# A change to a kernel

A Trainium2 kernel in raw Bass. Each change is traced through the code before it is run; then its result is given, and at the end why.

## The inputs

From the reference program:

~~~python
D_MODEL = 1024
BATCH = 1
SEQ = 1024
DEPTH = 1
CHUNK = 64
Q_BLOCK = 128
HEAD_DIM = 64
A_HEADS = 4
A_VDIM = 2 * HEAD_DIM
B_HEADS = 8
B_LEFT_CHUNKS = 8
B_BAND = (B_LEFT_CHUNKS + 1) * CHUNK
B_REL_CLIP = 128
C_HEADS = 8
T5_BUCKETS = 32
T5_MAX_DIST = 2048
N_BRANCH = 3
A_QK_W = A_HEADS * 2 * HEAD_DIM
A_V_W = A_HEADS * A_VDIM
B_W = B_HEADS * HEAD_DIM
C_W = C_HEADS * HEAD_DIM
IN_WIDTH = 2 * A_QK_W + A_V_W + 3 * B_W + 3 * C_W + C_HEADS + N_BRANCH * D_MODEL
D_FF = -(-8 * D_MODEL // (3 * 256)) * 256
RMS_EPS = 1e-6
NEG_INF = -1e30
kernel_name = "hybrid_gated_diff_band_forget_block"
_drawn_inputs = setup_inputs
def setup_inputs(seed: int = 0) -> dict:
    key = jax.random.key(seed)
    ks = jax.random.split(key, 20)
    f32 = jnp.float32
    nrm = lambda k, shape, s: jax.random.normal(k, shape, f32) * s
    return {
        "x": nrm(ks[0], (BATCH, SEQ, D_MODEL), 1.0),
        "norm_mix_g": 1.0 + nrm(ks[1], (DEPTH, D_MODEL), 0.05),
        "w_in": nrm(ks[2], (DEPTH, D_MODEL, IN_WIDTH), D_MODEL ** -0.5),
        "b_forget": jax.random.uniform(ks[3], (DEPTH, C_HEADS), f32, 2.0, 6.0),
        "diff_lambda": nrm(ks[4], (DEPTH, 4, HEAD_DIM), 0.1),
        "diff_subln_g": 1.0 + nrm(ks[5], (DEPTH, A_VDIM), 0.05),
        "t5_table": nrm(ks[6], (T5_BUCKETS, A_HEADS), 0.5),
        "b_rel_table": nrm(ks[7], (DEPTH, B_REL_CLIP + CHUNK, B_HEADS), 0.5),
        "w_br_a": nrm(ks[8], (DEPTH, A_V_W, D_MODEL), A_V_W ** -0.5),
        "w_br_b": nrm(ks[9], (DEPTH, B_W, D_MODEL), B_W ** -0.5),
        "w_br_c": nrm(ks[10], (DEPTH, C_W, D_MODEL), C_W ** -0.5),
        "w_out": nrm(ks[11], (DEPTH, D_MODEL, D_MODEL), D_MODEL ** -0.5),
        "norm_ffn_g": 1.0 + nrm(ks[12], (DEPTH, D_MODEL), 0.05),
        "w_gate_up": nrm(ks[13], (DEPTH, D_MODEL, 2 * D_FF), D_MODEL ** -0.5),
        "w_down": nrm(ks[14], (DEPTH, D_FF, D_MODEL), D_FF ** -0.5),
        "final_norm_g": 1.0 + nrm(ks[15], (D_MODEL,), 0.05),
    }
def setup_inputs(seed=0):
    import zlib
    import numpy as np
    out = dict(_drawn_inputs(seed))
    spreads = {}
    factors = {'diff_lambda': 50.801}
    for name, (base, spread) in spreads.items():
        noise = np.random.default_rng([zlib.crc32(name.encode()), seed]).standard_normal(out[name].shape)
        drawn = base * np.exp(spread * noise) if base else spread * noise
        out[name] = __import__('jax').numpy.asarray(drawn.astype(out[name].dtype))
    for name, factor in factors.items():
        out[name] = (out[name] * factor).astype(out[name].dtype)
    return out
~~~

## The kernel

This version passes the check below. Parts that the changes do not touch are left out, as marked.

~~~python
import math
from contextlib import ExitStack
import numpy as np
import concourse.bass as bass
from concourse import mybir
F32 = mybir.dt.float32
F32R = mybir.dt.float32r
ALU = mybir.AluOpType
ACT = mybir.ActivationFunctionType
AX = mybir.AxisListType
P = 128
D = 1024
# ... lines 13 to 15 left out
HALF = 512
# ... lines 17 to 33 left out
UNITS = 12
UPB = UNITS // N_BRANCH
STEPS = 16
GROUPS = 8
BAND_TILES = 5
A_SPAN = T
B_SPAN = BAND_TILES * P
A_VEC = A_SPAN + P - 1
B_VEC = B_SPAN + P - 1
EARLY_UNITS = 2
def place_of(branch, s):
    if branch == 0:
        return divmod(s, 2)
    return 2 * (s // 4) + s % 2, s % 4 // 2
def tiles_of(branch, i):
    if branch == 1:
        first = max(0, i - BAND_TILES + 1)
        return first, i + 1 - first
    return 0, i + 1
def chunks_of(branch, i):
    n = tiles_of(branch, i)[1]
    return [n] if n <= 4 else [(n + 1) // 2, n // 2]
def turns_of(branch):
    return [s for s in range(STEPS) if branch > 0 or s % 2 == 1]
def chunks_through(branch, s):
    return sum(len(chunks_of(branch, place_of(branch, x)[0])) for x in turns_of(branch) if x <= s)
def halves_of(n):
    return (1, n * P) if n <= 4 else (2, n * P // 2)
UNIT_CHUNKS = [chunks_through(b, STEPS - 1) for b in range(N_BRANCH)]
UNIT_OUTS = 8
assert all(c % 2 == 0 for c in UNIT_CHUNKS)
V_CHUNKS = 2
PIECE_K = 2
# ... lines 67 to 75 stand in the diff
assert PIECES_BEFORE + sum(PIECES_AT) == 6 * GROUP_PIECES
def counts(b, it, du):
    unit = UPB * b + du + 2 * it
    local = du + 2 * it
    chunks = sum(UNIT_CHUNKS[:b]) * UPB + UNIT_CHUNKS[b] * local
    return dict(unit=unit, local=local, step=STEPS * unit, chunks=chunks, outs=UNIT_OUTS * unit,
                banks=chunks + V_CHUNKS * unit)
def build(nc, x, norm_mix_g, w_in, b_forget, diff_lambda, diff_subln_g, t5_table, b_rel_table,
          w_br_a, w_br_b, w_br_c, w_out, norm_ffn_g, w_gate_up, w_down, final_norm_g,
          t5_onehot, rel_onehot, out):
    scratch = dict(
        vec_a=nc.dram_tensor("vec_a_scratch", (A_HEADS, A_VEC), F32, kind="Internal").ap(),
        vec_b=nc.dram_tensor("vec_b_scratch", (B_HEADS, B_VEC), F32, kind="Internal").ap(),
        bias_a=nc.dram_tensor("bias_a_scratch", (P, A_HEADS, A_VEC), F32, kind="Internal").ap(),
        bias_b=nc.dram_tensor("bias_b_scratch", (P, B_HEADS, B_VEC), F32, kind="Internal").ap(),
        neg_c=nc.dram_tensor("neg_c_scratch", (C_HEADS, T), F32, kind="Internal").ap(),
        heads_a=nc.dram_tensor("heads_a_scratch", (T, BR_W), F32, kind="Internal").ap(),
        heads_bc=nc.dram_tensor("heads_bc_scratch", (N_BRANCH - 1, UPB, P, T), F32, kind="Internal").ap(),
    )
    x_tiles = x[0].rearrange("(t p) d -> p t d", p=P)
    w_in_k = w_in[0].rearrange("(k p) n -> p k n", p=P)
    with ExitStack() as whole:
        sb = lambda name, shape, dt=F32: whole.enter_context(nc.sbuf_tensor(name, shape, dt))
        keep = dict(
            ident_r=sb("ident_r", [P, P], F32R),
            c_col=sb("c_col", [P, TT * C_HEADS]), neg_lam=sb("neg_lam", [P, 1]),
            gain_mix=sb("gain_mix", [P, KT]), gain_sub=sb("gain_sub", [P, 1]),
            gain_ffn=sb("gain_ffn", [P, KT]),
            h_hi=sb("h_hi", [P, KT, T], F32R), h_lo=sb("h_lo", [P, KT, T], F32R),
            bias=sb("bias", [P, 2, 2, T]),
            gate_first=sb("gate_first", [P, T]),
            w_raw=sb("w_raw", [P, 2, KT, P]),
            w_hi=sb("w_hi", [P, 2, KT, P], F32R), w_lo=sb("w_lo", [P, 2, KT, P], F32R),
        )
        keep["heads_stored"] = whole.enter_context(nc.semaphore("heads_stored"))
        ps = whole.enter_context(nc.psum_tensor("ps", [P, 8 * HALF], F32))
        block_norm(nc, ps, keep, scratch, x_tiles, norm_mix_g, w_in_k, b_forget, diff_lambda,
                   diff_subln_g, t5_table, b_rel_table, norm_ffn_g, t5_onehot, rel_onehot)
        block_attention(nc, ps, keep, scratch, w_in_k, w_br_b)
        with ExitStack() as late:
            merged = late.enter_context(nc.sbuf_tensor("merged", [P, KT * T], F32))
            keep["act_hi"] = late.enter_context(nc.sbuf_tensor("act_hi", [P, BR_K, T], F32R))
            keep["act_lo"] = late.enter_context(nc.sbuf_tensor("act_lo", [P, BR_K, T], F32R))
            block_merge(nc, ps, keep, scratch, merged, w_in_k, (w_br_a, w_br_b, w_br_c), w_out)
            block_ffn(nc, ps, keep, merged, x_tiles, w_out, w_gate_up, w_down, final_norm_g, out)
def bank(ps, n, width=HALF, rows=P):
    return ps[0:rows, n * HALF:n * HALF + width]
# ... lines 123 to 126 left out
def block_norm(nc, ps, keep, scratch, x_tiles, norm_mix_g, w_in_k, b_forget, diff_lambda, diff_subln_g,
               t5_table, b_rel_table, norm_ffn_g, t5_onehot, rel_onehot):
    h_hi, h_lo = keep["h_hi"], keep["h_lo"]
    with ExitStack() as ctx:
        sb = lambda name, shape, dt=F32: ctx.enter_context(nc.sbuf_tensor(name, shape, dt))
        sem = lambda name: ctx.enter_context(nc.semaphore(name))
# ... lines 133 to 198 left out
        def _(act):
# ... lines 200 to 217 left out
            for g in range(2 * KT):
                half, k = divmod(g, KT)
                act.wait_ge(turned, g + 1)
                nc.scalar.activation(h_hi[:, k, half * HALF:(half + 1) * HALF], bank(ps, g % 4), ACT.Copy,
                                     scale=keep["gain_mix"][:, k:k + 1]).then_inc(h_hi_done, 1)
# ... lines 223 to 227 left out
            for half in range(2):
                act.wait_ge(logit, half + 1)
                nc.scalar.activation(z[:, half * HALF:(half + 1) * HALF], bank(ps, 4 + half, rows=C_HEADS), ACT.Identity,
# ... lines 231 to 236 left out
        def _(dve):
# ... lines 238 to 242 left out
            for n, (lo, hi) in enumerate(a_cuts):
                dve.wait_ge(vec_ready, n + 1)
                nc.vector.tensor_copy(t5_vec[:, lo:hi], bank(ps, n, hi - lo, A_HEADS)).then_inc(vec_out, 1)
            for n, (lo, hi) in enumerate(b_cuts):
                dve.wait_ge(vec_ready, len(a_cuts) + n + 1)
                nc.vector.tensor_copy(rel_vec[:, lo:hi], bank(ps, 4 + n, hi - lo, B_HEADS)).then_inc(vec_out, 1)
# ... lines 249 to 251 left out
            for j in range(2):
                nc.vector.tensor_tensor_reduce(
                    out=lam_prod[:, j, :], in0=lam_in[:, 2 * j * HD:(2 * j + 1) * HD],
                    in1=lam_in[:, (2 * j + 1) * HD:(2 * j + 2) * HD], scale=1.0, scalar=0.0,
# ... lines 256 to 268 left out
            for g in range(2 * KT):
# ... lines 270 to 272 left out
                nc.vector.scalar_tensor_tensor(out=h_lo[part], in0=bank(ps, g % 4), scalar=keep["gain_mix"][:, k:k + 1],
# ... lines 274 to 286 left out
            nc.vector.tensor_copy(keep["c_col"][:, :], bank(ps, 6, TT * C_HEADS)).then_inc(c_out, 1)
        @block.tensor
        def _(pe):
            pe.wait_ge(tables_loaded, 96)
            for n, (lo, hi) in enumerate(a_cuts):
                nc.tensor.matmul(bank(ps, n, hi - lo, A_HEADS), t5[:, :], t5_hot[:, lo:hi], start=True, stop=True).then_inc(vec_ready, 1)
            for n, (lo, hi) in enumerate(b_cuts):
                nc.tensor.matmul(bank(ps, 4 + n, hi - lo, B_HEADS), rel[:, 0, :], rel_hot[:, 0, lo:hi], start=True, stop=False)
                nc.tensor.matmul(bank(ps, 4 + n, hi - lo, B_HEADS), rel[0:REL_ROWS - P, 1, :], rel_hot[0:REL_ROWS - P, 1, lo:hi],
# ... lines 296 to 298 left out
            for half in range(2):
                for k in range(KT):
# ... lines 301 to 304 left out
                    for j in range(4):
                        last = nc.tensor.transpose(bank(ps, g % 4)[:, j * P:(j + 1) * P],
# ... lines 307 to 310 left out
                for k in range(KT):
                    pe.wait_ge(h_lo_done, half * KT + k + 1)
                    last = three_passes(nc, bank(ps, 4 + half, rows=C_HEADS), wf_hi[:, k, :], wf_lo[:, k, :],
# ... lines 314 to 316 left out
            for half in range(2):
                cols = slice(half * HALF, (half + 1) * HALF)
                for k in range(KT):
                    three_passes(nc, bank(ps, half), keep["w_hi"][:, 0, k, :], keep["w_lo"][:, 0, k, :],
                                 h_hi[:, k, cols], h_lo[:, k, cols], k == 0, k == KT - 1)
            pe.wait_ge(cum_done, 1)
            for i in range(TT):
                last = nc.tensor.transpose(ps[:, 6 * HALF + i * C_HEADS:6 * HALF + (i + 1) * C_HEADS],
                                           cum[:, i * P:(i + 1) * P], ident[0:C_HEADS, 0:C_HEADS])
            last.then_inc(c_turned, 1)
def newton_rstd(nc, link, rstd, mean, root, inv, tmp):
    link(nc.vector.reciprocal(inv, root))
    link(nc.vector.tensor_tensor(tmp, inv, inv, ALU.mult))
    link(nc.vector.tensor_tensor(tmp, tmp, mean, ALU.mult))
    link(nc.vector.tensor_scalar(tmp, tmp, -0.5, 1.5, ALU.mult, ALU.add))
    link(nc.vector.tensor_tensor(rstd, inv, tmp, ALU.mult))
def block_attention(nc, ps, keep, scratch, w_in_k, w_br_b):
    h_hi, h_lo, ident = keep["h_hi"], keep["h_lo"], keep["ident_r"][:, :].bitcast(F32)
    with ExitStack() as ctx:
        sb = lambda name, shape, dt=F32: ctx.enter_context(nc.sbuf_tensor(name, shape, dt))
        sem = lambda name: ctx.enter_context(nc.semaphore(name))
        q_st = sb("q_stack", [P, 2, 2, T], F32R)
        k_st = sb("k_stack", [P, 2, 4, T], F32R)
        v_st = sb("v_split", [P, 2, TT, 2 * P], F32R)
        v_fm = keep["gate_first"]
        bias = keep["bias"]
        w_raw, w_hi, w_lo = keep["w_raw"], keep["w_hi"], keep["w_lo"]
        with ExitStack() as first:
            sa = lambda name, shape, dt=F32: first.enter_context(nc.sbuf_tensor(name, shape, dt))
            probs_a = sa("probs_a", [P, 4, T])
            pta_hi, pta_lo = sa("probs_ta_hi", [P, 4, HALF], F32R), sa("probs_ta_lo", [P, 4, HALF], F32R)
        probs_bc = sb("probs_bc", [P, 3, T])
        ptb_hi, ptb_lo = sb("probs_tb_hi", [P, 2, TT, 2 * P], F32R), sb("probs_tb_lo", [P, 2, TT, 2 * P], F32R)
        heads = sb("heads_out", [P, T])
# ... lines 351 to 357 stand in the diff
        proj_ready, proj_hi, proj_out = sem("proj_ready"), sem("proj_hi"), sem("proj_out")
        k_shifted = sem("k_shifted")
        bias_loaded = [sem("bias_loaded0"), sem("bias_loaded1")]
        bias_cut, bias_masked = sem("bias_cut"), sem("bias_masked")
        scores_ready, scores_read, shift_ready = sem("scores_ready"), sem("scores_read"), sem("shift_ready")
        scores_seen = sem("scores_seen")
        probs_ready, rinv_ready, ratio_ready, mixed = sem("probs_ready"), sem("rinv_ready"), sem("ratio_ready"), sem("maps_mixed")
        scaled = sem("probs_scaled")
        turned, turned_hi, turned_out = sem("chunk_turned"), sem("chunk_hi"), sem("chunk_out")
        pv_chunk, pv_group, o_low_ready, o_out = sem("pv_chunk"), sem("pv_group"), sem("o_low_ready"), sem("o_out")
        heads_loaded = sem("first_heads_loaded")
        mask_made, causal_done = sem("mask_made"), sem("causal_done")
        heads_stored = keep["heads_stored"]
        scores = [ps[:, m * 2 * HALF:(m + 1) * 2 * HALF] for m in range(2)]
        def scores_view(s, n):
            pieces, width = halves_of(n)
            return scores[s % 2].rearrange("p (h c) -> p h c", h=2)[:, 0:pieces, 0:width]
        def row_view(row, n):
            return row.rearrange("p (h c) -> p h c", h=halves_of(n)[0])
        def probs_of(b, s):
            return probs_a[:, s % 4, :] if b == 0 else probs_bc[:, s % 3, :]
        turn_bank = [bank(ps, 4), bank(ps, 5)]
        pv_bank = bank(ps, 7)
# ... lines 381 to 387 stand in the diff
            i = 2 * (g // 2)
            first = tiles_of(b, i)[0]
            return first, i + 2 - first
        def turned_place(pt, b, i, m, tile, size):
            at = tiles_of(b, i)[0] + tile - keys_of(b, 2 * (i // 2))[0]
            return pt[:, m, at:at + size, (i % 2) * P:(i % 2 + 1) * P]
        PART = [1, 0, 2]
        LAST_SLAB = 3 * UNITS - 1
        block = ctx.enter_context(nc.Block())
        @block.sync
        def _(sp):
            def load_slab(w):
                unit, j = divmod(w, 3)
                b, u = divmod(unit, UPB)
                col = b * BR_COLS + PART[j] * BR_W + u * P
                sp.wait_ge(w_split, w - 1)
                sp.dma_start(w_raw[:, w % 2, :, :], w_in_k[:, :, col:col + P]).then_inc(w_loaded[w % 2], 16)
            def load_bias(unit):
                b, u = divmod(unit, UPB)
                dst = bias[:, unit % 2, :, :]
                if b == 0:
                    src = bass.AP(scratch["bias_a"].tensor, u * A_VEC + P - 1, [[A_HEADS * A_VEC - 1, P], [0, 2], [1, A_SPAN]])
                elif b == 1:
                    dst = bias[:, unit % 2, :, T - B_SPAN:T]
                    src = bass.AP(scratch["bias_b"].tensor, 2 * u * B_VEC + P - 1,
                                  [[B_HEADS * B_VEC - 1, P], [B_VEC, 2], [1, B_SPAN]])
                else:
                    src = bass.AP(scratch["neg_c"].tensor, 2 * u * T, [[0, P], [T, 2], [1, T]])
                sp.dma_start(dst, src).then_inc(bias_loaded[unit % 2], 16)
            def shift_k(unit):
                sp.wait_ge(proj_out, 6 * unit + 2)
                buf = k_st[:, unit % 2, :, :].bitcast(F32)
                sp.dma_start(buf[HD:P, 0:2, :], buf[0:HD, 0:2, :]).then_inc(k_shifted, 16)
                sp.dma_start(buf[0:HD, 2:4, :], buf[HD:P, 2:4, :]).then_inc(k_shifted, 16)
            def store_heads(unit):
                b, u = divmod(unit, UPB)
                if b == 0:
                    sp.wait_ge(o_out, UNIT_OUTS * (unit + 1))
                    sp.dma_start(scratch["heads_a"].rearrange("(t p) f -> p t f", p=P)[:, :, u * P:(u + 1) * P],
                                 heads.rearrange("p (t f) -> p t f", f=P)).then_inc(heads_stored, 16)
                else:
                    sp.wait_ge(o_out, UNIT_OUTS * (unit + 1))
# ... lines 430 to 437 left out
            for unit in range(UNITS):
# ... lines 439 to 448 left out
                elif unit + 2 == UNITS:
# ... lines 450 to 495 left out
        def _(act):
# ... lines 497 to 499 left out
            def project_out(unit, g, par):
                cols, src = slice((g % 2) * HALF, (g % 2 + 1) * HALF), proj_bank(unit, g)
                act.wait_ge(proj_ready, 6 * unit + (g + 1))
                if isinstance(unit, int) and unit == UNITS:
                    nc.scalar.activation(keep["gate_first"][:, cols], src, ACT.Copy).then_inc(proj_out, 1)
                elif g >= 4:
                    nc.scalar.activation(v_fm[:, cols], src, ACT.Copy).then_inc(proj_out, 1)
                elif g < 2:
                    nc.scalar.activation(k_st[0:HD, par, 0, cols], src[0:HD, :], ACT.Copy).then_inc(proj_hi, 1)
                    nc.scalar.activation(k_st[HD:P, par, 2, cols], src[HD:P, :], ACT.Copy).then_inc(proj_hi, 1)
                else:
                    nc.scalar.activation(q_st[0:HD, par, 0, cols], src[0:HD, :], ACT.Copy, scale=HD ** -0.5).then_inc(proj_hi, 1)
                    nc.scalar.activation(q_st[HD:P, par, 1, cols], src[HD:P, :], ACT.Copy, scale=HD ** -0.5).then_inc(proj_hi, 1)
            def v_hi(b, c, lc, par):
                act.wait_ge(turned, c["banks"] + (lc + 1))
                if b == 0:
                    dst = v_st[:, par, 4 * lc:4 * lc + 4, 0:P]
                    src = turn_bank[lc % 2].rearrange("p (t f) -> p t f", t=4)
                else:
                    dst = v_st[:, par, 4 * lc:4 * lc + 4, :].rearrange("p t (m x f) -> p t m x f", m=2, x=2)[:, :, :, 0, :]
                    src = turn_bank[lc % 2].rearrange("p (t m f) -> p t m f", t=4, m=2)
                nc.scalar.activation(dst, src, ACT.Copy).then_inc(turned_hi, 1)
            def exp(b, c, s):
                n = tiles_of(b, place_of(b, s)[0])[1] * P
                if b == 2:
                    act.wait_ge(shift_ready, STEPS * (c["unit"] - 2 * UPB) + (s + 1))
                else:
                    act.wait_ge(scores_read, c["step"] + (s + 1))
                row = probs_of(b, s)[:, 0:n]
                nc.scalar.activation(row, row, ACT.Exp, scale=-1.0,
                                     bias=(shift if b == 2 else neg_max)[:, s % 4:s % 4 + 1],
                                     accum_out=rowsum[:, s % 4:s % 4 + 1]).then_inc(probs_ready, 1)
            def chunks_hi(b, c, s):
                done, tile = chunks_through(b, s - 1), 0
                i, m = place_of(b, s)
                for j, size in enumerate(chunks_of(b, i)):
                    lc = done + j
                    act.wait_ge(turned, c["banks"] + (V_CHUNKS + lc + 1))
                    if b == 0:
                        if lc >= 4:
                            act.wait_ge(pv_chunk, c["chunks"] + (lc - 3))
                        nc.scalar.activation(pta_hi[:, lc % 4, 0:size * P], turn_bank[lc % 2][:, 0:size * P], ACT.Copy).then_inc(turned_hi, 1)
                    else:
                        nc.scalar.activation(turned_place(ptb_hi, b, i, m, tile, size),
                                             turn_bank[lc % 2][:, 0:size * P].rearrange("p (t q) -> p t q", q=P),
                                             ACT.Copy).then_inc(turned_hi, 1)
                    tile += size
            def o_low_a(c, i):
# ... lines 548 to 554 stand in the diff
                act.wait_ge(pv_group, GROUPS * (c["unit"] - UPB) + (g + 1))
                nc.scalar.activation(o_low[near, :], pv_half(g)[far, :], ACT.Copy).then_inc(o_low_ready, 1)
            def unit_body(b, it, du, last=False):
                c = counts(b, it, du)
                slab = 3 * (c["unit"] + 1)
                turns = turns_of(b)
                exp(b, c, 0)
                exp(b, c, 1)
# ... lines 563 to 572 stand in the diff
                        project_out(c["unit"] + 1, EVAC_AT[s], 1 - du)
                    if s in turns:
                        chunks_hi(b, c, s)
                    if s + 2 < STEPS:
                        exp(b, c, s + 2)
                    if last and s == 3:
                        act.wait_ge(w_loaded[1], 8 * LAST_SLAB + 24)
                        nc.scalar.activation(w_hi[:, 1, 0:BR_K, :], w_raw[:, 1, 0:BR_K, :], ACT.Copy).then_inc(w_hi_done, 1)
                    if not last and s in SPLIT_AT:
                        j = SPLIT_AT[s]
# ... lines 583 to 588 stand in the diff
            split_hi(2, 0, 1)
            project_out(0, 2, 0)
            project_out(0, 3, 0)
            split_hi(3, 1, 1)
            act.wait_ge(proj_out, 4)
            project_out(0, 4, 0)
            project_out(0, 5, 0)
            for b in range(2):
                with act.Fori(0, UPB // 2) as it:
                    unit_body(b, it, 0)
                    unit_body(b, it, 1)
            unit_body(2, 0, 0)
            unit_body(2, 0, 1)
            unit_body(2, 1, 0)
            unit_body(2, 1, 1, last=True)
        @block.vector
        def _(dve):
            def project_low(unit, g, par):
                cols, src = slice((g % 2) * HALF, (g % 2 + 1) * HALF), proj_bank(unit, g)
                if g >= 4:
                    return
                dve.wait_ge(proj_hi, 8 * unit + (2 * g + 1))
                if g < 2:
                    nc.vector.tensor_tensor(k_st[0:HD, par, 1, cols], src[0:HD, :],
                                            k_st[0:HD, par, 0, cols].bitcast(F32), ALU.subtract)
                    dve.wait_ge(proj_hi, 8 * unit + (2 * g + 2))
                    nc.vector.tensor_tensor(k_st[HD:P, par, 3, cols], src[HD:P, :],
                                            k_st[HD:P, par, 2, cols].bitcast(F32), ALU.subtract).then_inc(proj_out, 1)
                else:
                    nc.vector.scalar_tensor_tensor(out=q_st[HD:P, par, 0, cols], in0=src[0:HD, :], scalar=HD ** -0.5,
                                                   in1=q_st[0:HD, par, 0, cols].bitcast(F32), op0=ALU.mult, op1=ALU.subtract)
                    dve.wait_ge(proj_hi, 8 * unit + (2 * g + 2))
                    nc.vector.scalar_tensor_tensor(out=q_st[0:HD, par, 1, cols], in0=src[HD:P, :], scalar=HD ** -0.5,
                                                   in1=q_st[HD:P, par, 1, cols].bitcast(F32), op0=ALU.mult,
                                                   op1=ALU.subtract).then_inc(proj_out, 1)
# ... lines 624 to 633 left out
            def read_scores(b, c, s):
# ... lines 635 to 645 left out
                nc.vector.tensor_tensor_reduce(out=row_view(probs_of(b, s)[:, 0:n * P], n), in0=scores_view(s, n),
                                               in1=row_view(window, n), scale=-1.0,
                                               scalar=3.0e38, op0=ALU.add, op1=ALU.min,
                                               accum_out=neg_max[:, col]).then_inc(scores_read, 1)
                if b == 2:
                    h = 2 * c["local"] + m
                    c_q = keep["c_col"][:, i * C_HEADS + h:i * C_HEADS + h + 1]
                    dve.wait_ge(scores_read, c["step"] + (s + 1))
                    nc.vector.tensor_scalar(shift[:, col], neg_max[:, col], c_q, c_q, ALU.subtract, ALU.add).then_inc(shift_ready, 1)
            def chunks_low(b, c, s):
                done, tile = chunks_through(b, s - 1), 0
                i, m = place_of(b, s)
                for j, size in enumerate(chunks_of(b, i)):
                    lc = done + j
                    dve.wait_ge(turned_hi, c["banks"] + (V_CHUNKS + lc + 1))
                    if b == 0:
                        nc.vector.tensor_tensor(pta_lo[:, lc % 4, 0:size * P], turn_bank[lc % 2][:, 0:size * P],
                                                pta_hi[:, lc % 4, 0:size * P].bitcast(F32), ALU.subtract).then_inc(turned_out, 1)
                    else:
                        nc.vector.tensor_tensor(turned_place(ptb_lo, b, i, m, tile, size),
                                                turn_bank[lc % 2][:, 0:size * P].rearrange("p (t q) -> p t q", q=P),
                                                turned_place(ptb_hi, b, i, m, tile, size).bitcast(F32),
                                                ALU.subtract).then_inc(turned_out, 1)
                    tile += size
            def scale_probs(b, c, s):
                turns = STEPS * (c["unit"] - UPB) + (s + 1)
                row = probs_of(b, s)[:, 0:tiles_of(b, place_of(b, s)[0])[1] * P]
                dve.wait_ge(probs_ready, c["step"] + (s + 1))
                nc.vector.reciprocal(rinv[:, s % 4:s % 4 + 1], rowsum[:, s % 4:s % 4 + 1]).then_inc(rinv_ready, 1)
                dve.wait_ge(rinv_ready, UPB * UNIT_OUTS + turns)
                nc.vector.tensor_scalar(row, row, rinv[:, s % 4:s % 4 + 1], None, ALU.mult).then_inc(scaled, 1)
            def mix_maps(c, i):
# ... lines 678 to 686 stand in the diff
                                               in1=probs_a[:, q, 0:n], op0=ALU.mult, op1=ALU.add).then_inc(mixed, 1)
            def heads_room(c):
                dve.wait_ge(heads_stored, 16 * (c["unit"] + 1))
            def o_out_a(c, i):
                if i == 0:
# ... lines 692 to 698 stand in the diff
                if g == 0:
                    heads_room(c)
                dve.wait_ge(o_low_ready, c["outs"] + (g + 1))
                nc.vector.tensor_tensor(heads[near, g // 2 * 2 * P:(g // 2 + 1) * 2 * P], pv_half(g)[near, :],
                                        o_low[near, :], ALU.add).then_inc(o_out, 1)
            def unit_body(b, it, du, project=True):
                c = counts(b, it, du) | {"par": du}
                turns = turns_of(b)
                if b < 2:
                    dve.wait_ge(bias_masked, c["unit"] + 1)
                    if b == 1:
                        dve.wait_ge(bias_cut, c["local"] + 1)
                else:
                    dve.wait_ge(bias_loaded[du], 16 * (c["unit"] // 2 + 1))
                read_scores(b, c, 0)
                read_scores(b, c, 1)
                for lc in range(V_CHUNKS):
                    v_low(b, c, lc, du)
# ... lines 717 to 726 stand in the diff
                        project_low(c["unit"] + 1, EVAC_AT[s], 1 - du)
                    if s + 2 < STEPS:
                        read_scores(b, c, s + 2)
                    if b > 0 and s + 1 < STEPS:
# ... lines 731 to 736 stand in the diff
            nc.vector.tensor_copy(causal_r[:, :], mask_tile).then_inc(causal_done, 1)
            for b in range(2):
                with dve.Fori(0, UPB // 2) as it:
                    unit_body(b, it, 0)
                    unit_body(b, it, 1)
            unit_body(2, 0, 0)
            unit_body(2, 0, 1)
            unit_body(2, 1, 0)
            unit_body(2, 1, 1, project=False)
        @block.tensor
        def _(pe):
            def piece(unit, n, slot):
                g, part = divmod(n, GROUP_PIECES)
                j = g // 2
                cols = slice((g % 2) * HALF, (g % 2 + 1) * HALF)
# ... lines 752 to 758 stand in the diff
                if part == GROUP_PIECES - 1:
                    last.then_inc(proj_ready, 1)
            def score(b, c, s, last):
                i, m = place_of(b, s)
                par = c["par"]
                first, n = tiles_of(b, i)
                pieces, width = halves_of(n)
                if s == 0:
                    pe.wait_ge(proj_out, 6 * c["unit"] + 4)
                    pe.wait_ge(k_shifted, 32 * c["unit"] + 32)
# ... lines 769 to 775 stand in the diff
                    diagonal = b == 2 and piece == pieces - 1
                    dst = scores[s % 2][:, piece * HALF:piece * HALF + width]
                    nc.tensor.matmul(dst, q, k_st[:, par, 2 * m, keys], start=True, stop=False)
                    last_one = nc.tensor.matmul(dst, q, k_st[:, par, 2 * m + 1, keys], start=False, stop=not diagonal)
                    if diagonal:
                        last_one = nc.tensor.matmul(dst[:, width - P:width], keep["ident_r"][:, :], causal_r[:, :],
                                                    start=False, stop=True)
                last_one.then_inc(scores_ready, 1)
            def turn_v(c):
                pe.wait_ge(proj_out, 6 * c["unit"] + 6)
                for lc in range(V_CHUNKS):
                    for j in range(4):
                        last = nc.tensor.transpose(turn_bank[lc % 2][:, j * P:(j + 1) * P],
                                                   v_fm[:, (4 * lc + j) * P:(4 * lc + j + 1) * P], ident[:, :])
                    last.then_inc(turned, 1)
            def turn_probs(b, c, s):
                done = chunks_through(b, s - 1)
                i = place_of(b, s)[0]
                if b == 0:
                    pe.wait_ge(mixed, c["outs"] + (i + 1))
                    src = probs_a[:, 2 * (i % 2), :]
                else:
                    pe.wait_ge(scaled, STEPS * (c["unit"] - UPB) + (s + 1))
                    src = probs_of(b, s)
                tile = 0
                for j, size in enumerate(chunks_of(b, i)):
                    lc = done + j
                    pe.wait_ge(turned_out, c["banks"] + (V_CHUNKS + lc - 1))
                    for x in range(size):
                        last = nc.tensor.transpose(turn_bank[lc % 2][:, x * P:(x + 1) * P],
                                                   src[:, tile * P:(tile + 1) * P], ident[:, :])
                        tile += 1
                    last.then_inc(turned, 1)
            def times_v_a(c, i):
                done = chunks_through(0, 2 * i)
                n = i + 1
                tile = 0
                if i >= 1:
                    pe.wait_ge(o_out, c["outs"] + i)
                for j, size in enumerate(chunks_of(0, i)):
                    lc = done + j
                    pe.wait_ge(turned_out, c["banks"] + (V_CHUNKS + lc + 1))
                    for x in range(size):
                        v = v_st[:, c["par"], tile, :]
                        nc.tensor.matmul(pv_bank[:, 0:2 * P], pta_hi[:, lc % 4, x * P:(x + 1) * P], v,
                                         start=tile == 0, stop=False)
                        last = nc.tensor.matmul(pv_bank[:, 0:2 * P], pta_lo[:, lc % 4, x * P:(x + 1) * P], v,
                                                start=False, stop=tile == n - 1)
                        tile += 1
                    last.then_inc(pv_chunk, 1)
# ... lines 826 to 835 stand in the diff
                for k in both + one:
                    lo = 0 if first + k <= i else P
                    hi = 2 * P if first + k >= tiles_of(b, i + 1)[0] else P
                    v = v_st[:, c["par"], first + k, m * P:(m + 1) * P]
                    nc.tensor.matmul(pv_half(g)[:, lo:hi], v, ptb_hi[:, m, k, lo:hi], start=k == both[0], stop=False)
                    last = nc.tensor.matmul(pv_half(g)[:, lo:hi], v, ptb_lo[:, m, k, lo:hi], start=False, stop=k == (both + one)[-1])
                last.then_inc(pv_group, 1)
            def unit_body(b, it, du, last=False):
                c = counts(b, it, du) | {"par": du}
                turns = turns_of(b)
                pieces_at = LAST_PIECES_AT if last else PIECES_AT
                done = [0]
                def next_pieces(n):
                    for _ in range(n):
                        slab = done[0] // (2 * GROUP_PIECES)
                        piece(c["unit"] + 1, done[0], (1 + du + slab) % 2)
                        done[0] += 1
                score(b, c, 0, last)
                score(b, c, 1, last)
                if not last:
                    next_pieces(PIECES_BEFORE_V)
                turn_v(c)
                if not last:
                    next_pieces(PIECES_BEFORE - PIECES_BEFORE_V)
                for s in range(STEPS + 1):
                    if s + 2 < STEPS:
                        score(b, c, s + 2, last)
                    if s in turns:
                        turn_probs(b, c, s)
                    next_pieces(pieces_at[s])
                    if s >= 2 and s % 2 == 0:
                        if b == 0:
# ... lines 868 to 882 left out
def block_merge(nc, ps, keep, scratch, merged, w_in_k, w_br, w_out):
    h_hi, h_lo, ident = keep["h_hi"], keep["h_lo"], keep["ident_r"][:, :].bitcast(F32)
    with ExitStack() as ctx:
        sb = lambda name, shape, dt=F32: ctx.enter_context(nc.sbuf_tensor(name, shape, dt))
        sem = lambda name: ctx.enter_context(nc.semaphore(name))
# ... lines 888 to 921 left out
        def turn_view(t):
            return bank(ps, 4 + t % 4 if isinstance(t, int) else 4).rearrange("p (k f) -> p k f", k=BR_K)
# ... lines 924 to 963 left out
        def _(act):
# ... lines 965 to 976 left out
            def o_high(b, t):
# ... lines 978 to 981 left out
                nc.scalar.activation(o_hi[b % 2][:, :, bass.ds(t * P, P)], turn_view(t), ACT.Copy,
                                     scale=keep["gain_sub"][:, :]).then_inc(o_hi_done, 1)
            def tile_body(b, nt, q):
# ... lines 985 to 994 left out
                for half in range(2):
# ... lines 996 to 998 left out
                    src = keep["gate_first"][:, half * HALF:(half + 1) * HALF] if isinstance(q, int) and q == 0 else bank(ps, half)
# ... lines 1000 to 1020 left out
        def _(dve):
# ... lines 1022 to 1029 left out
            def o_low(b, t):
# ... lines 1031 to 1062 left out
            def tile_body(b, nt, q):
                if isinstance(q, int) and q == 0:
                    gate_low(1)
                    for t in range(TURNS):
                        o_low(0, t)
                if b and isinstance(nt, int) and nt == 0:
                    o_low(b, TURNS - 1)
# ... lines 1070 to 1072 left out
                if b < N_BRANCH - 1 and not (isinstance(nt, int) and nt == 0):
                    o_low(b + 1, nt - 1)
                if isinstance(q, int) and q == LAST:
                    split_first()
                elif not (isinstance(q, int) and q == 0):
                    gate_low(q + 1)
                for half in range(2):
# ... lines 1080 to 1082 left out
                    nc.vector.tensor_tensor(prod[:, half, :] if b else dst, bank(ps, 2 + half), sig[:, half, :],
# ... lines 1084 to 1104 left out
        def _(pe):
# ... lines 1106 to 1111 left out
            def gate(q, halves=(0, 1)):
                pe.wait_ge(g_split, q + 1)
                for half in halves:
                    cols = slice(half * HALF, (half + 1) * HALF)
                    for k in range(KT):
                        last = three_passes(nc, bank(ps, half), g_hi[:, k, :], g_lo[:, k, :],
                                            h_hi[:, k, cols], h_lo[:, k, cols], k == 0, k == KT - 1)
                    last.then_inc(gate_ready, 1)
            def tile_body(b, nt, q):
# ... lines 1121 to 1125 left out
                elif isinstance(q, int) and q == 1:
# ... lines 1127 to 1134 left out
                for half in range(2):
                    cols = slice(half * HALF, (half + 1) * HALF)
                    for k in range(BR_K):
                        last = three_passes(nc, bank(ps, 2 + half), b_hi[:, k, :], b_lo[:, k, :],
# ... lines 1139 to 1142 left out
def block_ffn(nc, ps, keep, merged, x_tiles, w_out, w_gate_up, w_down, final_norm_g, out):
# ... lines 1144 to 1148 left out
    with ExitStack() as ctx:
        sb = lambda name, shape, dt=F32: ctx.enter_context(nc.sbuf_tensor(name, shape, dt))
        sem = lambda name: ctx.enter_context(nc.semaphore(name))
# ... lines 1152 to 1183 left out
        def turn_bank(g):
            return bank(ps, 4 * (g // KT) + g % 4)
# ... lines 1186 to 1237 left out
        def slot_free(eng, kind, i):
            if kind in (D0, D1):
                eng.wait_ge(down_ready, OUTS * i + OUTS * OUT_GROUPS)
            elif kind in (D0_LAST, D1_LAST):
                eng.wait_ge(gate_ready if kind == D0_LAST else up_ready, 4 * PAIRS)
            elif kind in (G0, U0):
# ... lines 1244 to 1248 left out
        def _(act):
# ... lines 1250 to 1254 left out
            def silu_part(i, j):
                for half in range(2):
# ... lines 1257 to 1260 left out
                    nc.scalar.activation(silu[:, half, :], bank(ps, half), ACT.Silu).then_inc(silu_done, 1)
# ... lines 1262 to 1289 left out
            def h_high(half):
                for k in range(KT):
                    g = half * KT + k
                    act.wait_ge(turned, g + 1)
                    nc.scalar.activation(h_hi[:, k, half * HALF:(half + 1) * HALF], turn_bank(g), ACT.Copy,
                                         scale=keep["gain_ffn"][:, k:k + 1]).then_inc(h2_hi, 1)
# ... lines 1296 to 1329 left out
        def _(dve):
# ... lines 1331 to 1340 left out
            def add_group(group, outputs=range(OUTS)):
                for o in outputs:
# ... lines 1343 to 1345 left out
                    nc.vector.tensor_tensor(res[:, t, cols], res[:, t, cols], bank(ps, 4 + o % 4), ALU.add).then_inc(added, 1)
            def hid_part(i, par, j):
                for half in range(2):
# ... lines 1349 to 1353 left out
                    nc.vector.tensor_tensor(hid[:, half, :], bank(ps, 2 + half), silu[:, half, :], ALU.mult).then_inc(hid_done, 1)
# ... lines 1355 to 1374 left out
            def scale(half, tiles):
# ... lines 1376 to 1407 left out
            scale(0, range(0, 2))
            add_group(group, [11])
            scale(0, range(2, 4))
# ... lines 1411 to 1416 left out
            scale(1, range(4))
# ... lines 1418 to 1455 left out
        def _(pe):
            def down(group, a, w, outputs=range(OUTS)):
                for o in outputs:
# ... lines 1459 to 1462 left out
                    for kk in range(2):
                        last = three_passes(nc, bank(ps, 4 + o % 4), a[kk][0][:, rows], a[kk][1][:, rows],
# ... lines 1465 to 1469 left out
            def up(slab, base_bank, ready, halves=(0, 1)):
# ... lines 1471 to 1474 left out
                for half in halves:
# ... lines 1476 to 1478 left out
                    for k in range(KT):
                        last = three_passes(nc, bank(ps, base_bank + half), wh[:, k, :], wl[:, k, :],
# ... lines 1481 to 1558 left out
~~~

## The check

Each version is built for the chip and then run in the instruction-level simulator with its race detector on. The run must end, and the outputs must be finite and agree with the reference within bounds. A version can fail by a data race, a semaphore race, a deadlock, NaN or inf, wrong values, a read of memory that it has not written, or a refusal by the build. The simulator fills memory that was never written with NaN and refuses most reads of bytes that still belong to an earlier tile.

## Change 1, to the kernel above

~~~diff
--- before.py
+++ after.py
@@ -67,9 +67,10 @@
 GROUP_PIECES = KT // PIECE_K
 PIECES_BEFORE = 4
 PIECES_BEFORE_V = 2
-PIECES_AT = [2, 2, 2, 2, 0, 2, 2, 0, 2, 2, 0, 1, 1, 1, 1, 0, 0]
-EVAC_AT = {0: 0, 2: 1, 4: 2, 7: 3, 10: 4, 16: 5}
-SPLIT_AT = {0: 1, 5: 2, 10: 3}
+PIECES_AT = [2, 2, 2, 2, 1, 1, 1, 1, 0, 1, 1, 1, 1, 1, 1, 2, 0]
+EVAC_AT = {0: 0, 2: 1, 4: 2, 8: 3, 13: 4, 16: 5}
+SPLIT_AT = {0: 1, 4: 2, 8: 3}
+PROJ_BANKS = (3, 6, 1, 6, 6, 6)
 LAST_PIECES_AT = [0, 1, 0, 1, 0, 1, 0, 1, 0, 1, 0, 1, 0, 1, 1, 0, 0]
 LAST_EVAC_AT = {8: 0, 16: 1}
 assert sum(LAST_PIECES_AT) == 2 * GROUP_PIECES
@@ -351,7 +352,8 @@
         o_low = sb("o_low", [P, 2 * P])
         causal_r = sb("causal_r", [P, P], F32R)
         mask_tile = heads[:, 0:P]
-        neg_max, shift, rowsum, rinv = (sb(n, [P, 4]) for n in ("neg_max", "shift", "rowsum", "rinv"))
+        neg_max, shift, rowsum = (sb(n, [P, 4]) for n in ("neg_max", "shift", "rowsum"))
+        rinv = sb("rinv", [P, 8])
         ratio = sb("ratio", [P, 2])
         w_loaded = [sem("w_loaded0"), sem("w_loaded1")]
         w_hi_done, w_split = sem("w_hi_done"), sem("w_split")
@@ -381,7 +383,7 @@
         def proj_bank(unit, g):
             if isinstance(unit, int) and unit in (0, UNITS):
                 return bank(ps, (0, 1, 2, 3, 5, 6)[g] if unit == 0 else 6)
-            return bank(ps, (3, 1, 6, 6, 6, 6)[g])
+            return bank(ps, PROJ_BANKS[g])
         def pv_half(g):
             return pv_bank[:, (g % 2) * 2 * P:(g % 2 + 1) * 2 * P]
         def keys_of(b, g):
@@ -548,7 +550,7 @@
                 act.wait_ge(pv_chunk, c["chunks"] + chunks_through(0, 2 * i + 1))
                 act.wait_ge(rinv_ready, c["outs"] + (i + 1))
                 nc.scalar.activation(o_low[:, i % 2 * P:(i % 2 + 1) * P], pv_bank[:, P:2 * P], ACT.Copy,
-                                     scale=rinv[:, 2 * (i % 2):2 * (i % 2) + 1]).then_inc(o_low_ready, 1)
+                                     scale=rinv[:, 2 * (i % 4):2 * (i % 4) + 1]).then_inc(o_low_ready, 1)
             def o_low_bc(c, g):
                 m = g % 2
                 near, far = slice(m * HD, (m + 1) * HD), slice((1 - m) * HD, (2 - m) * HD)
@@ -563,10 +565,6 @@
                 for lc in range(V_CHUNKS):
                     v_hi(b, c, lc, du)
                 for s in range(STEPS + 2):
-                    if b == 0 and s >= 3 and s % 2 == 1:
-                        o_low_a(c, (s - 3) // 2)
-                    if b > 0 and s >= 3 and s % 2 == 1:
-                        o_low_bc(c, (s - 3) // 2)
                     if last and s in LAST_EVAC_AT:
                         project_out(UNITS, LAST_EVAC_AT[s], 0)
                     elif not last and s in EVAC_AT:
@@ -583,6 +581,10 @@
                         odd = 3 * (du + 1) + j
                         act.wait_ge(proj_ready, 2 * (slab + (j - 1)))
                         split_hi(slab + j, odd % 2, 6 * b + 3 * it + odd // 2)
+                    if b == 0 and s >= 3 and s % 2 == 1:
+                        o_low_a(c, (s - 3) // 2)
+                    if b > 0 and s >= 3 and s % 2 == 1:
+                        o_low_bc(c, (s - 3) // 2)
             act.sem_inc(w_hi_done, 2)
             project_out(0, 0, 0)
             project_out(0, 1, 0)
@@ -678,9 +680,10 @@
                 q = 2 * (i % 2)
                 n = (i + 1) * P
                 dve.wait_ge(probs_ready, c["step"] + (2 * i + 2))
-                nc.vector.reciprocal(rinv[:, q:q + 2], rowsum[:, q:q + 2]).then_inc(rinv_ready, 1)
+                r = 2 * (i % 4)
+                nc.vector.reciprocal(rinv[:, r:r + 2], rowsum[:, q:q + 2]).then_inc(rinv_ready, 1)
                 dve.wait_ge(rinv_ready, c["outs"] + (i + 1))
-                nc.vector.tensor_scalar(ratio[:, i % 2:i % 2 + 1], rowsum[:, q:q + 1], rinv[:, q + 1:q + 2],
+                nc.vector.tensor_scalar(ratio[:, i % 2:i % 2 + 1], rowsum[:, q:q + 1], rinv[:, r + 1:r + 2],
                                         keep["neg_lam"][:, :], ALU.mult, ALU.mult).then_inc(ratio_ready, 1)
                 dve.wait_ge(ratio_ready, c["outs"] + (i + 1))
                 nc.vector.scalar_tensor_tensor(out=probs_a[:, q, 0:n], in0=probs_a[:, q + 1, 0:n], scalar=ratio[:, i % 2:i % 2 + 1],
@@ -692,7 +695,7 @@
                     heads_room(c)
                 dve.wait_ge(o_low_ready, c["outs"] + (i + 1))
                 nc.vector.scalar_tensor_tensor(out=heads[:, i * P:(i + 1) * P], in0=pv_bank[:, 0:P],
-                                               scalar=rinv[:, 2 * (i % 2):2 * (i % 2) + 1], in1=o_low[:, i % 2 * P:(i % 2 + 1) * P],
+                                               scalar=rinv[:, 2 * (i % 4):2 * (i % 4) + 1], in1=o_low[:, i % 2 * P:(i % 2 + 1) * P],
                                                op0=ALU.mult, op1=ALU.add).then_inc(o_out, 1)
             def o_out_bc(c, g):
                 near = slice((g % 2) * HD, (g % 2 + 1) * HD)
@@ -717,10 +720,6 @@
                 if b > 0:
                     scale_probs(b, c, 0)
                 for s in range(STEPS + 2):
-                    if b == 0 and s >= 3 and s % 2 == 1:
-                        o_out_a(c, (s - 3) // 2)
-                    if b > 0 and s >= 3 and s % 2 == 1:
-                        o_out_bc(c, (s - 3) // 2)
                     if b == 0 and s % 2 == 0 and s < STEPS:
                         mix_maps(c, s // 2)
                     if project and s in EVAC_AT:
@@ -731,6 +730,10 @@
                         scale_probs(b, c, s + 1)
                     if s in turns:
                         chunks_low(b, c, s)
+                    if b == 0 and s >= 3 and s % 2 == 1:
+                        o_out_a(c, (s - 3) // 2)
+                    if b > 0 and s >= 3 and s % 2 == 1:
+                        o_out_bc(c, (s - 3) // 2)
             for g in range(4):
                 project_low(0, g, 0)
             dve.wait_ge(mask_made, 2)
@@ -752,7 +755,8 @@
                 if part == 0 and g % 2 == 0:
                     pe.wait_ge(w_split, 3 * unit + (j + 1))
                 if part == 0 and not (isinstance(unit, int) and unit == 0):
-                    pe.wait_ge(proj_out, 6 * unit + g)
+                    same = [x for x in range(g) if PROJ_BANKS[x] == PROJ_BANKS[g]]
+                    pe.wait_ge(proj_out, 6 * unit + (same[-1] + 1 if same else 0))
                 for k in range(PIECE_K * part, PIECE_K * (part + 1)):
                     last = three_passes(nc, proj_bank(unit, g), w_hi[:, slot, k, :], w_lo[:, slot, k, :],
                                         h_hi[:, k, cols], h_lo[:, k, cols], k == 0, k == KT - 1)
@@ -769,7 +773,7 @@
                 if s >= 2:
                     pe.wait_ge(scores_read, c["step"] + (s - 1))
                 if s == STEPS // 2 and not last:
-                    pe.wait_ge(proj_out, 6 * c["unit"] + 8)
+                    pe.wait_ge(proj_out, 6 * c["unit"] + 9)
                 q = q_st[:, par, m, i * P:(i + 1) * P]
                 for piece in range(pieces):
                     keys = slice(first * P + piece * width, first * P + (piece + 1) * width)
@@ -826,10 +830,7 @@
             def times_v_bc(b, c, g):
                 i, m = 2 * (g // 2), g % 2
                 first, n = keys_of(b, g)
-                if g >= 2:
-                    pe.wait_ge(o_out, c["outs"] + (g - 1))
-                elif b == 1 and g == 0:
-                    pe.wait_ge(o_out, c["outs"])
+                pe.wait_ge(o_out, c["outs"] + g)
                 pe.wait_ge(turned_out, c["banks"] + (V_CHUNKS + chunks_through(b, 2 * g + 1)))
                 both = [k for k in range(n) if first + k <= i and first + k >= tiles_of(b, i + 1)[0]]
                 one = [k for k in range(n) if k not in both]
~~~

### Trace

1. Hunks in order.
- Constants: `PIECES_AT`, `EVAC_AT` and `SPLIT_AT` are retimed; `PROJ_BANKS = (3, 6, 1, 6, 6, 6)` is new.
- `rinv` grows from [P,4] to [P,8], 16 more bytes per partition.
- `proj_bank` uses `PROJ_BANKS`: group 1 goes to bank 6, group 2 to bank 1.
- `o_low_a`, `mix_maps` and `o_out_a` index `rinv` by `2*(i%4)`.
- ACT `o_low_*` and DVE `o_out_*` move to the end of each step.
- PE `piece` waits on `proj_out` only for the previous user of the same bank.
- `score` at s=8 waits for `proj_out` +9 instead of +8.
- `times_v_bc` always waits for `o_out >= outs + g`.

2. Piece schedule. The new `PIECES_AT` sums to 8+4+0+6+2 = 20, and 20+4 = 24 = 6·4, so the assert holds with `GROUP_PIECES` = 4.
Cumulative pieces after each step: before 4; s0 6, s1 8, s2 10, s3 12, s4 13, s7 16, s9 17, s12 20, s13 21, s14 22, s15 24.
- g0 runs before the loop and g1 in s0–s1.
- g2 runs in s2–s3, g3 in s4–s7, g4 in s9–s12 and g5 in s13–s15.
- Evacuation: g0 at s0, g1 at s2, g2 at s4, g3 at s8, g4 at s13, g5 at s16.

3. `piece` waits, with U the next unit. g0 (bank 3) and g1 (bank 6) wait for 6U. g2 (bank 1) also waits for 6U. g3 waits for 6U+2, g4 for 6U+4 and g5 for 6U+5.
For U below `UNITS`, bank 6 reuse is covered: g1 waits for unit U−1's g5 (6U), g3 for g1, g4 for g3 and g5 for g4.
Banks 3 and 1 were last used as projection banks by unit U−1, which 6U covers.

4. Can `proj_out` be met by different increments? DVE increments g0–g3 and ACT increments g4 and g5.
- ACT g4 at s13 waits on `proj_ready`, from PE g4, which waited for 6U+4. So it follows all four DVE increments.
- DVE g0 of U follows PE g0, which waited for 6U.
The sequence is total and this suspicion closes.

5. Bank 1 against scores. `scores[0]` is banks 0–1 and `scores[1]` is banks 2–3. The second bank is used only when `n > 4`.
- Branch 0: i = s//2, so n>4 starts at s=8.
- Branches 1 and 2: i = 2(s//4)+s%2, which gives i=4 at s=8 with n=5.
Score 8 is issued at PE step 6 and waits for 6·unit+9 = 6U+3, the evacuation of g2 from bank 1. That also covers g0 in bank 3 for score 9.
In the other direction, g2 writes bank 1 after unit U−2's score 14 was read. PE `score(2)` waits `scores_read >= step+1`, a DVE-ordered count past that read, and it is issued at PE step 0, before g2. Bank 3 for g0 has no such direct wait before the loop. There g0's bank, position and wait value (`6*unit+0`) are unchanged. `score(0)` also follows `turn_probs(15)` of the previous unit, whose `mixed`/`scaled` wait follows `exp(15)` and so `read_scores(15)`. This closes.

6. Deadlock at score 8? PE step 6 needs DVE `project_low(g2)` at s4. That needs ACT `project_out` at s4, which needs g2, finished at PE s3.
ACT's step-3 tail `o_low(0)` needs `times_v` at PE s2. Nothing here depends on PE step 6.

7. Weight splits.
- PE g2 at s2 needs `w_split >= 3U+2`, split j=1 at ACT s0, which waits `proj_ready >= 2·slab` = 6U.
- j=2 at ACT s4 waits for 6U+2 (g1 done at PE s1). It overwrites slab j=0's slot, which g0 and g1 read, so it is covered. It is needed at PE s9.
- j=3 at s8 waits for 6U+4, and g3 ends at PE s7. It overwrites j=1's slot, read by g2 and g3, so it is covered.
The DVE or Pool low-split lines are left out.

8. g3 evacuation at s8. ACT s8 waits for PE s7. PE s7 first runs `score(9)`, which needs `scores_read` of score 7 (DVE s5), then `turn_probs(7)`.
- For b>0 that needs `scaled` from DVE s6, after `exp(7)` at ACT s5.
- For b=0 it needs `mixed(3)` from DVE s6.
PE s9 g4 needs DVE s8 `project_low`, which follows DVE s7's `o_out(2)`. That needs ACT s7's `o_low(2)`, which needs `times_v(2)` at PE s6. All edges point backwards.

9. g4 evacuation at s13 writes `v_fm`, which `turn_v` read at the unit's start. `proj_ready` follows on PE. PE s13 g5 waits for 6U+5 after `turn_probs(13)`. ACT s13 issues `project_out` before `chunks_hi(13)` and needs only g4 (PE s12), so there is no cycle.

10. `times_v` waits. The call lines are partly left out; the printed condition `s >= 2 and s % 2 == 0` and the wait on `chunks_through(b, 2g+1)` fit group g at PE step 2g+2.
It waits `o_out >= outs+g`, which is `o_out(g−1)` at the tail of DVE step 2g+1. That needs `o_low(g−1)` at the tail of ACT step 2g+1, which needs `chunks_hi(2g+1)` (PE step 2g+1) and `times_v(g−1)` (PE step 2g). There is no cycle.
The stronger wait also keeps PE's write to bank 7 after DVE's and ACT's reads of group g−1. The Trainium skill, "PSUM — Partial Sum Buffer", warns that disjoint columns of one bank still collide. For g=0 the wait is `outs`, all of the previous unit's outputs.

11. `rinv` in branch 0. DVE step s now runs `mix_maps(s//2)` at even s, and `o_out_a(i)` at the tail of step 2i+3. So `mix_maps(i+2)` at step 2i+4 still follows `o_out_a(i)`.
Slot `2*(i%4)` is rewritten by i+4, long after ACT's `o_low_a(i)`, since `o_out_a(i)` waited on `o_low_ready`. Slots 0–7 are all written before their reads. `ratio` reads `r+1` after the `rinv_ready` wait.
Across the branch 0→1 boundary, `scale_probs` writes slots 0–3 after all `o_out_a`. The last reads there are slots 4–7.

12. `o_low` reuse.
- Branch 0: `o_low_a(i)` overwrites the half read by `o_out_a(i−2)`. It waits on `pv_chunk`, and `times_v_a(i)` waited `o_out >= outs+i`.
- Branches 1 and 2: `o_low_bc(g)` waits on `pv_group`, with the new `outs+g` wait behind it.
Both are covered.

13. Probability-buffer reuse. `exp(s+2)` and `read_scores(s+2)` no longer follow `o_*` of the same step.
- For b>0, `read_scores(s+2)` overwrites slot (s−1)%3, read by `turn_probs(s−1)`. DVE's `chunks_low(s−1)` waited on `turned_hi`, which covers it.
- For b=0, `read_scores(s+2)` at even s overwrites slot (s−2)%4, read by `turn_probs(s−1)`, and is covered the same way.
- `ptb_hi[m]`: group g is read at PE step 2g+2. The next writers for map m are at steps 4(g//2+1)+2m, that is ≥ 2g+4, behind `turned` from a later PE instruction.
- `rowsum[s%4]` is rewritten by `exp(s+2)`, which waits on a `read_scores` that follows the DVE readers of step s−2. These lines are unmoved.

14. Weighing. No cycle and no unordered access appear in the printed lines. The riskiest new access is projection g2 in bank 1, shared with `scores[0]`; `pe.wait_ge(proj_out, 6 * c["unit"] + 9)` closes it. The left-out SP, Pool and low-split lines remain unseen. The forecast is a pass.

Verdict before the run: it passes the check (chance of passing: 77 in 100).

### Result

The version passed the check. It also gave the right result on a Trainium2 chip.

## Why change 1 passed

A near version failed with a data race:

~~~text
PsumBankConflict: PSUM bank conflict (core 0): PE WRITE(ps) and the earlier Activation READ(ps) both use PSUM bank 7, partitions 64-95, and nothing orders them: the earlier instruction is Activation instruction #274 and engine PE is only synchronized with Activation instructions through #272.
Prior Instruction I-1483 : ACT Activation wait:S[pv_group]>=R[Activation_tmp_1480] out=[dt.float32@o_low_set:[[256, 64], [1, 256]]] in=[dt.float32@ps_set+265728:[[4096, 64], [1, 256]], 0, 1, 0] func=ActivationFunctionType.Copy  update:S[o_low_ready]++1
[cut]
~~~

From that version to this one:

~~~diff
--- before.py
+++ after.py
@@ -831,8 +831,5 @@
                 i, m = 2 * (g // 2), g % 2
                 first, n = keys_of(b, g)
-                if g >= 2:
-                    pe.wait_ge(o_out, c["outs"] + (g - 1))
-                elif b == 1 and g == 0:
-                    pe.wait_ge(o_out, c["outs"])
+                pe.wait_ge(o_out, c["outs"] + g)
                 pe.wait_ge(turned_out, c["banks"] + (V_CHUNKS + chunks_through(b, 2 * g + 1)))
                 both = [k for k in range(n) if first + k <= i and first + k >= tiles_of(b, i + 1)[0]]
~~~

The exposed place is PSUM bank 7. `pv_half(g)` alternates between the two column halves of `pv_bank`, so consecutive groups share one bank. The Trainium skill, "PSUM — Partial Sum Buffer", states the deciding rule: two engines on one bank × quadrant collide even at disjoint columns.

The old wait, `c["outs"] + (g - 1)`, covers only group g−2, and group 1 has no `o_out` wait at all. In the original kernel ACT ran `o_low_bc(g−1)` at the head of step 2g+1, before `chunks_hi(2g+1)`, and DVE ran `o_out_bc(g−1)` before `chunks_low(2g+1)`. PE's `turned_out` wait therefore likely covered both reads. The change moves them to the step's tail, behind those increments.

The message fits this. I-1483 waits on `pv_group` and copies PSUM into `o_low`, which is `o_low_bc`. Offset 265728 = 64·4096 + 7·512 gives partition 64, bank 7, column 0, so g is even. PE is synchronized only through #272 and the read is #274. The PE write is not printed; it is likely group g+1 in the other half.

`pe.wait_ge(o_out, c["outs"] + g)` closes it: `o_out_bc(g−1)` waits on `o_low_ready`, so both reads precede the write. By the skill's rule the near version could collide on a chip (not run).

The trace in hindsight. The forecast was right. Step 10 decided it: it tied `outs+g` to ACT's and DVE's reads of group g−1 in bank 7. It did not notice that moving `o_low_bc` behind `chunks_hi` and `o_out_bc` behind `chunks_low` makes this wait necessary rather than merely "stronger". Step 14 ranked bank 1 as the riskiest access; the near run points to bank 7.

Step 13 is false in one place: "`rowsum[s%4]` is rewritten by `exp(s+2)`". `exp(s+2)` writes slot (s+2)%4, the slot of step s−2; the ordering that the step gives holds for that slot.

Steps 7 and 10 rested on left-out lines: the low split and the `times_v` calls. The pass settles those doubts for this run.

To carry over. When a PSUM evacuation moves later in its engine's step, check whether the next matmul into the same bank relied on an increment that used to follow it. Where groups alternate column halves of one bank × quadrant, the writer must be ordered after the previous group's readers, directly or through another increment, not only after those two groups back.
